# A change to a kernel

A Trainium2 kernel in Tile for eight cores. Each change is traced through the code before it is run; then its result is given, and at the end why.

## The inputs

From the reference program:

~~~python
D_MODEL = 1024
BATCH = 1
SEQ = 512
DEPTH = 2
CHUNK = 64
ROPE_THETA = 10000.0
EPS = 1e-6
NEG = -1e30
N_BRANCH = 3
A_HEADS = 8
A_KV_HEADS = 2
A_HEAD_DIM = 64
A_WINDOW = 128
A_WIN_CHUNKS = A_WINDOW // CHUNK
A_WIDTH = A_HEADS * A_HEAD_DIM
A_KV_WIDTH = A_KV_HEADS * A_HEAD_DIM
B_HEADS = 4
B_KEY_DIM = 64
B_VAL_DIM = 128
B_GATE_RANK = 16
B_GATE_TAU = 16.0
B_KW = B_HEADS * B_KEY_DIM
B_WIDTH = B_HEADS * B_VAL_DIM
C_HEADS = 8
C_Q_RANK = 256
C_KV_RANK = 128
C_NOPE = 64
C_ROPE = 32
C_V = 64
C_WIDTH = C_HEADS * C_V
Q_BLOCK = 128
IN_SIZES = (
    A_WIDTH, A_KV_WIDTH, A_KV_WIDTH, A_WIDTH,
    B_KW, B_KW, B_WIDTH, B_GATE_RANK, B_WIDTH,
    C_Q_RANK, C_KV_RANK, C_ROPE, C_WIDTH,
    N_BRANCH * D_MODEL,
)
IN_WIDTH = sum(IN_SIZES)
kernel_name = "hybrid_swa_gla_mla_gated_merge"
_drawn_inputs = setup_float32
def setup_float32(seed: int = 0) -> dict:
    key = jax.random.key(0)
    ks = jax.random.split(key, 18)
    f32 = jnp.float32
    def nrm(k, shape, scale):
        return jax.random.normal(k, shape, f32) * scale
    return {
        "x": nrm(ks[0], (BATCH, SEQ, D_MODEL), 1.0),
        "norm_g": 1.0 + nrm(ks[1], (DEPTH, D_MODEL), 0.02),
        "w_in": nrm(ks[2], (DEPTH, D_MODEL, IN_WIDTH), D_MODEL ** -0.5),
        "a_sinks": nrm(ks[3], (DEPTH, A_HEADS), 0.5),
        "w_oa": nrm(ks[4], (DEPTH, A_WIDTH, D_MODEL), A_WIDTH ** -0.5),
        "w_alpha": nrm(ks[5], (DEPTH, B_GATE_RANK, B_KW), B_GATE_RANK ** -0.5),
        "b_alpha": nrm(ks[6], (DEPTH, B_KW), 0.1),
        "b_head_g": 1.0 + nrm(ks[7], (DEPTH, B_VAL_DIM), 0.02),
        "w_ob": nrm(ks[8], (DEPTH, B_WIDTH, D_MODEL), B_WIDTH ** -0.5),
        "cq_g": 1.0 + nrm(ks[9], (DEPTH, C_Q_RANK), 0.02),
        "w_uq": nrm(ks[10], (DEPTH, C_Q_RANK, C_HEADS * (C_NOPE + C_ROPE)), C_Q_RANK ** -0.5),
        "ckv_g": 1.0 + nrm(ks[11], (DEPTH, C_KV_RANK), 0.02),
        "w_ukv": nrm(ks[12], (DEPTH, C_KV_RANK, C_HEADS * (C_NOPE + C_V)), C_KV_RANK ** -0.5),
        "w_oc": nrm(ks[13], (DEPTH, C_WIDTH, D_MODEL), C_WIDTH ** -0.5),
        "w_out": nrm(ks[14], (DEPTH, D_MODEL, D_MODEL), D_MODEL ** -0.5),
        "final_g": 1.0 + nrm(ks[15], (D_MODEL,), 0.02),
    }
def setup_float32(seed=0):
    import zlib
    import numpy as np
    out = dict(_drawn_inputs(seed))
    spreads = {}
    factors = {'norm_g': 2.807,
     'a_sinks': 64.0,
     'b_alpha': 2.679,
     'b_head_g': 6.168,
     'cq_g': 8.0,
     'ckv_g': 8.0,
     'final_g': 8.214}
    for name, (base, spread) in spreads.items():
        noise = np.random.default_rng([zlib.crc32(name.encode()), seed]).standard_normal(out[name].shape)
        drawn = base * np.exp(spread * noise) if base else spread * noise
        out[name] = __import__('jax').numpy.asarray(drawn.astype(out[name].dtype))
    for name, factor in factors.items():
        out[name] = (out[name] * factor).astype(out[name].dtype)
    return out
def setup_inputs():
    return {k: jnp.asarray(v).astype(jnp.bfloat16) for k, v in setup_float32(0).items()}
~~~

## The kernel

This version passes the check below. Parts that the changes do not touch are left out, as marked.

~~~python
import numpy as np
from einops import rearrange as _er
from concourse import mybir, bass
F32 = mybir.dt.float32
F16 = mybir.dt.float16
BF = mybir.dt.bfloat16
ACT = mybir.ActivationFunctionType
ALU = mybir.AluOpType
AX = mybir.AxisListType
GROUPS = [list(range(8))]
EPS = 1e-6
SEQ, DM, L = 512, 1024, 2
O_QA, O_KA, O_VA, O_GA = 0, 512, 640, 768
O_QB, O_KB, O_VB, O_AB, O_GB = 1280, 1536, 1792, 2304, 2320
O_CL, O_GC, O_MG = 2832, 3248, 3760
SC_A = 64.0 ** -0.5
SC_C = 96.0 ** -0.5
def input_shard_spec():
    ax = ("core_a", "core_b", "hbm")
    return {
        "x": (None, ax, None),
        "w_oa": (None, None, ax),
        "w_ob": (None, None, ax),
        "w_oc": (None, None, ax),
        "w_out": (None, None, ax),
    }
def _tables():
    pos = np.arange(SEQ, dtype=np.float32)
    def ang(dim):
        inv = np.float32(10000.0) ** (-np.arange(0, dim, 2, dtype=np.float32) / np.float32(dim))
        return pos[:, None] * inv[None, :].astype(np.float32)
# ... lines 32 to 63 left out
    return cmat, cs_a, tc_rows, kr_rows, msk, sel.reshape(1024, 512)
class _K:
    pass
class View:
    def __init__(s, tile, idx, chain):
        s.tile, s.idx, s.chain = tile, idx, chain
    @property
    def shape(s):
        return s.idx.shape
    def __getitem__(s, i):
        return View(s.tile, s.idx[i], s.chain + (("__getitem__", (i,), {}),))
    def rearrange(s, p, **kw):
        return View(s.tile, _er(s.idx, p, **kw), s.chain + (("rearrange", (p,), kw),))
    def unsqueeze(s, d):
        return View(s.tile, np.expand_dims(s.idx, d), s.chain + (("unsqueeze", (d,), {}),))
    def broadcast_to(s, sh):
        return View(s.tile, np.broadcast_to(s.idx, tuple(sh)), s.chain + (("broadcast_to", (sh,), {}),))
    def mask(s):
        m = np.zeros(s.tile.cells, bool)
        m[s.idx[::16].ravel()] = True
        return m
    def real(s):
        r = s.tile.get()
        for name, a, kw in s.chain:
            r = getattr(r, name)(*a, **kw)
        return r
class LTile(View):
    def __init__(s, shape, dt, name, pool=None, tag=None, real=None, ready=0.0):
        f = int(np.prod(shape[1:]))
        idx = ((np.arange(shape[0]) // 32)[:, None] * f + np.arange(f)[None, :]).reshape(shape)
        View.__init__(s, s, idx, ())
        s.cells = ((shape[0] - 1) // 32 + 1) * f
        s.dims, s.dt, s.name, s.pool, s.tag, s.ready = shape, dt, name, pool, tag, ready
        s.obj, s.log, s.ops, s.bank = real, [], [], None
    def get(s):
        if s.obj is None:
            tag = f"bank{s.bank}" if s.pool.psum else s.tag
            s.obj = s.pool.p.tile(s.dims, s.dt, name=s.name, tag=tag)
        return s.obj
def _real(a):
    return a.real() if isinstance(a, View) else a
class Op:
    def __init__(s, eng, fn, reads, writes, cost):
        s.eng, s.fn, s.reads, s.writes, s.cost = eng, fn, reads, writes, cost
        s.deps, s.succ, s.tbl, s.lat, s.tail = set(), [], None, None, 0.0
def _dsize(dt):
    return 4 if dt == F32 else 2
def _cost(eng, meth, out, ins_, kw):
    n = int(np.prod(out.shape[1:]))
    if eng == "PE":
        n = int(np.prod(out.shape[1:]))
        c = max(0.07, n * 0.00055)
        return c * (3 if any(_dsize(v.tile.dt) == 4 for v in ins_) else 1)
    src = max([n] + [int(np.prod(v.shape[1:])) for v in ins_])
    if eng == "ACT":
        return 0.052 + src / 1200.0 + (0.09 if kw.get("accum_out") is not None else 0.0)
    if eng == "DVE":
        slow = any(_dsize(v.tile.dt) == 4 for v in ins_ + [out] if int(np.prod(v.shape[1:])) > 1)
        if meth == "reciprocal":
            return 0.1
        if slow:
            return 0.07 + src / 960.0
        return 0.07 + src / (960.0 if meth == "scalar_tensor_tensor" else 1920.0)
    if meth == "tensor_tensor" and kw.get("_pow"):
        return 0.35 + 0.16 * n
    return 0.12 + src / 520.0
LTile.pool_psum = property(lambda s: s.pool is not None and s.pool.psum)
LAT = 0.2
class _Pool:
    def __init__(s, p, psum):
        s.p, s.psum = p, psum
class _Eng:
    def __init__(s, g, eng, real):
        s.g, s.eng, s.real_eng = g, eng, real
    def __getattr__(s, meth):
        def call(*a, **kw):
            out = a[0] if a else kw["out"]
            writes = [out] + ([kw["accum_out"]] if kw.get("accum_out") is not None else [])
            reads = [v for v in list(a[1:]) + [kw[x] for x in kw if x not in ("out", "accum_out")] if isinstance(v, View)]
            ckw = dict(kw)
            if any(v is ALU.pow for v in a):
                ckw["_pow"] = True
            cost = _cost(s.eng, meth, out, reads, ckw)
            def fn():
                getattr(s.real_eng, meth)(*[_real(v) for v in a], **{x: _real(kw[x]) for x in kw})
            op = Op(s.eng, fn, reads, writes, cost)
            f = [v for v in a if v in (ACT.Softplus, ACT.Exp, ACT.Tanh)] if s.eng == "ACT" else []
            op.tbl = ("sp" if f[0] == ACT.Softplus else "exp") if f else None
            s.g.add(op)
        return call
class Graph:
    def __init__(g, tc, sb, ps):
        g.tc, g.nc = tc, tc.nc
        g.sb, g.pp = _Pool(sb, False), _Pool(ps, True)
        g.ops, g.tags = [], {}
        g.vector = _Eng(g, "DVE", g.nc.vector)
        g.scalar = _Eng(g, "ACT", g.nc.scalar)
        g.tensor = _Eng(g, "PE", g.nc.tensor)
        g.gpsimd = _Eng(g, "POOL", g.nc.gpsimd)
        g.loads, g.iters = [], 30
    def wrap(g, tile, shape, dt, name, ready=0.0):
        return LTile(shape, dt, name, real=tile, ready=ready)
    def tile(g, shape, dt, name, tag=None):
        t = LTile(shape, dt, name, pool=g.sb, tag=tag or name)
        g.tags.setdefault(t.tag, []).append(t)
        return t
    def ps(g, shape, dt=F32, name="ps"):
        return LTile(shape, dt, name, pool=g.pp)
    def add(g, op):
        op.i = len(g.ops)
        g.ops.append(op)
        op.ready0 = 0.0
        for kind, views in (("r", op.reads), ("w", op.writes)):
            for v in views:
                t = v.tile
                op.ready0 = max(op.ready0, t.ready)
                if t.obj is None and op not in t.ops:
                    t.ops.append(op)
                m = v.mask()
                for o, om, ok in t.log:
                    if o is not op and (kind == "w" or ok == "w") and (m & om).any():
                        op.deps.add(o)
        if op.eng == "PE":
            t = op.writes[0].tile
            if getattr(t, "last_pe", None) is not None:
                op.deps.add(t.last_pe)
            t.last_pe = op
        for kind, views in (("r", op.reads), ("w", op.writes)):
            for v in views:
                v.tile.log.append((op, v.mask(), kind))
    def send(g, dst, src, name, after=(), **pat):
        n = int(np.prod(src.shape)) * _dsize(src.tile.dt)
        a2a = "rearrange" in pat
        seg = n // src.shape[0] // (8 if a2a else 1)
        bts = n if a2a else 8 * n
        cost = bts / 360e3 * (2 if seg < 512 else 1)
        def fn():
            d = dst.real()
            with g.tc.collective(replica_groups=GROUPS, shared_outs=[d], sems=1, stream=name) as cc:
                c = cc.remote_dma_broadcast_einops(d, src.real(), remote_sem=cc.sems[0], **pat)
                cc.wait_inc(cc.sems[0], c, acquire=[d])
        trig = Op("POOL", fn, [src], [dst], 0.1)
        g.add(trig)
        trig.deps.update(after)
        op = Op("DMA", lambda: None, [], [dst], cost)
        op.lat = 0.4
        g.add(op)
        return trig
    def load(g, dst, src):
        n = int(np.prod(dst.shape))
        last = int(dst.shape[-1])
        if last == int(dst.tile.dims[-1]):
            last = n // int(dst.shape[0])
        b = _dsize(dst.tile.dt)
        op = Op("DMA", lambda: g.nc.sync.dma_start(out=dst.real(), in_=src), [], [dst], n * b / 360e3 * (2 if last * b < 512 else 1))
        op.lat = 0.9
        g.add(op)
        if g.loads:
            op.deps.add(g.loads[-1])
        g.loads.append(op)
        op.ready0 = 1.2 + 0.37 * len(g.loads)
    def store(g, dst, src):
        op = Op("SP", lambda: g.nc.sync.dma_start(out=dst, in_=src.real()), [src], [], 0.8)
        op.tail = 2.0
        g.add(op)
    def forward(g):
        for o in g.ops:
            o.left = len(o.deps)
            o.rt = o.ready0
        for t in g.ptiles:
            t.remaining = len(t.ops)
            t.bank = None
        free, tbl = dict.fromkeys(("PE", "ACT", "DVE", "POOL", "DMA", "SP"), 0.0), None
        bank_free = [0.0] * 8
        bank_owner = [None] * 8
        avail = [o for o in g.ops if o.left == 0]
        mk = 0.0
        count = 0
        while avail:
            best = None
            open_banks = [bank_free[b] for b in range(8) if bank_owner[b] is None]
            bmin = min(open_banks) if open_banks else None
            for o in avail:
                st = o.rt
                f = free[o.eng]
                if f > st:
                    st = f
                if o.ptile is not None and o.ptile.bank is None:
                    if bmin is None:
# ... lines 253 to 279 left out
            for x in o.succ:
                r = end + _lat(o, x)
                if r > x.rt:
                    x.rt = r
                x.left -= 1
                if x.left == 0:
                    avail.append(x)
        assert count == len(g.ops)
        return mk
    def backward(g):
        for o in g.ops:
            o.left = len(o.succ)
            o.rt = o.tail
        free = dict.fromkeys(("PE", "ACT", "DVE", "POOL", "DMA", "SP"), 0.0)
        avail = [o for o in g.ops if o.left == 0]
        while avail:
            best = None
            for o in avail:
                st = max(o.rt, free[o.eng])
                key = (int(st / 0.03), -o.end, -o.i)
                if best is None or key < best[0]:
                    best = (key, o, st)
            _, o, st = best
            o.pr = st + o.cost
            free[o.eng] = o.pr
            avail.remove(o)
            for d in o.deps:
                d.rt = max(d.rt, o.pr + _lat(d, o))
                d.left -= 1
                if d.left == 0:
                    avail.append(d)
    def save(g, mk):
        g.best = mk
        for o in g.ops:
            o.keep = (o.st, o.end, o.pr)
        for t in g.ptiles:
            t.keep = t.bank
    def emit(g):
        ops = g.ops
        for tag, ts in g.tags.items():
            for a, b in zip(ts, ts[1:]):
                for o in b.ops:
                    o.deps.update(x for x in a.ops if x is not o)
        for o in ops:
            o.deps = {d for d in o.deps if d.i < o.i}
            for d in o.deps:
                d.succ.append(o)
        g.ptiles = []
        for o in ops:
            o.ptile = next((v.tile for v in o.writes if v.tile.pool_psum), None)
            o.pall = {v.tile for v in o.reads + o.writes if v.tile.pool_psum}
            for t in o.pall:
                if t not in g.ptiles:
                    g.ptiles.append(t)
        for o in reversed(ops):
            o.pr = o.cost + max([o.tail] + [x.pr + _lat(o, x) for x in o.succ])
        g.best = None
        rng = np.random.default_rng(7)
        for it in range(g.iters):
            mk = g.forward()
            if mk is not None and (g.best is None or mk < g.best):
                g.save(mk)
            if mk is None or it % 5 == 4:
                z = rng.standard_normal(len(ops)) * 0.6
                for o, e in zip(ops, z):
                    o.pr = o.keep[2] + e
            else:
                g.backward()
        for o in ops:
            o.st, o.end, o.pr = o.keep
        for t in g.ptiles:
            t.bank = t.keep
        done = set()
        for o in sorted(ops, key=lambda o: (o.st, o.i)):
            assert all(d in done for d in o.deps)
            done.add(o)
            o.fn()
def _lat(a, b):
    if a.lat is not None:
        return 0.0 if b.eng == "DMA" else a.lat
    if a.eng == "POOL" and b.eng == "DMA" and a.cost == 0.1:
        return 0.7
    if b.eng == "DMA":
        return 0.3
    if a.eng == b.eng:
        return {"PE": 0.0, "ACT": 0.05, "DVE": 0.1, "POOL": 0.05}.get(a.eng, 0.0)
    return LAT
def kernel(tc, ins, outs):
    nc = tc.nc
    k = _K()
    k.tc, k.nc, k.ins, k.outs = tc, nc, ins, outs
    pid = nc.sync.partition_id()
    k.pid = pid
# ... lines 373 to 378 left out
    d_sel = nc.inline_tensor(sel, name="c_sel")
    with (
        tc.sbuf_pool(name="cst", bufs=1) as cst,
        tc.sbuf_pool(name="wts", bufs=1) as wts,
        tc.sbuf_pool(name="act", bufs=1) as act,
        tc.sbuf_pool(name="tmp", bufs=2) as tmp,
        tc.psum_pool(name="psum", bufs=1) as psp,
    ):
        g = k.g = Graph(tc, act, psp)
# ... lines 388 to 390 left out
        def const(shape, dt, name, ready=2.0):
            t = cst.tile(shape, dt, name=name)
            return g.wrap(t, shape, dt, name, ready)
        def setup(shape, dt, name, val):
            v = const(shape, dt, name, 3.0)
            nc.gpsimd.memset(v.real(), val)
            return v
        k.nc = g
        W = [_K() for _ in range(L)]
        k.cm = const([128, 386], F16, "cm", 2.8)
        nc.scalar.dma_start(out=k.cm.real(), in_=d_cmat[:, :])
        k.xo_rows = const([128, 1024], BF, "xo_rows")
        k.vecs = const([22, 128], BF, "vecs")
# ... lines 404 to 435 left out
        k.msk = const([2, 512], BF, "msk")
        g.gpsimd.tensor_copy(k.msk[:], k.mskf[:])
        k.ident = k.cm[:, 0:128]
        E = mybir.EngineType
        k.idb = g.tile([128, 128], BF, "idb")
        g.vector.tensor_copy(k.idb[:], k.ident)
        k.idf = g.tile([128, 128], F32, "idf")
        g.vector.tensor_copy(k.idf[:], k.ident)
        k.dup = g.tile([64, 128], F32, "dup")
        k.stk = g.tile([128, 64], F32, "stk")
        for h in range(2):
            g.gpsimd.tensor_copy(k.dup[:, 64 * h:64 * h + 64], k.cm[0:64, 0:64])
            r = slice(64 * h, 64 * h + 64)
            g.gpsimd.tensor_copy(k.stk[r, :], k.cm[r, 64 * h:64 * h + 64])
        Layer(k, W, 0).run()
        k.sel = const([128, 4, 128], F32, "sel")
# ... lines 452 to 463 left out
        Layer(k, W, 1).run()
        with tc.manual_schedule(engines={E.PE, E.Activation, E.DVE, E.Pool}):
            g.emit()
def wsrc(k, l, off, n):
    return k.ins["w_in"][l, :, off:off + n].rearrange("(k p) c -> p k c", p=128)
def wdyn(k, l, off, n):
    return k.ins["w_in"][l, :, bass.ds(off, n)].rearrange("(k p) c -> p k c", p=128)
def wtile(k, shape, name, tag=None):
    return k.g.tile(shape, BF, name, tag)
def load_clat(k, W, l):
    w = W[l]
    w.cl = wtile(k, [128, 8, 416], f"wcl{l}", "wcl")
    src = wsrc(k, l, O_CL, 416)
    for h in range(2):
        k.g.load(w.cl[:, 4 * h:4 * h + 4, :], src[:, 4 * h:4 * h + 4, :])
def load_tm(k, W, l):
    w, ld, pid = W[l], k.g.load, k.pid
    w.tm = wtile(k, [128, 8, 272], f"wtm{l}", "wtm")
    h, s = pid // 2, pid % 2
    ld(w.tm[:, :, 256:272], wsrc(k, l, O_AB, 16))
    ld(w.tm[:, :, 0:64], wdyn(k, l, O_KB + h * 64, 64))
    ld(w.tm[:, :, 64:128], wdyn(k, l, O_VA + (pid // 4) * 64, 64))
    ld(w.tm[:, :, 128:192], wdyn(k, l, O_VB + h * 128 + (1 - s) * 64, 64))
    ld(w.tm[:, :, 192:256], wdyn(k, l, O_VB + pid * 64, 64))
    w.wal = wtile(k, [17, 64], f"wal{l}")
    ld(w.wal[0:16, :], k.ins["w_alpha"][l, :, bass.ds(h * 64, 64)])
    ld(w.wal[16:17, :], k.ins["b_alpha"][l:l + 1, bass.ds(h * 64, 64)])
def load_fm(k, W, l, t):
    w, ld, pid = W[l], k.g.load, k.pid
    if not hasattr(w, "fm"):
        w.fm = [None] * 3
    w.fm[t] = wtile(k, [128, 8, 128], f"wfm{l}{t}", f"wfm{t}")
    a, b = [
        (O_QA + pid * 64, O_KA + (pid // 4) * 64),
        (O_GA + pid * 64, O_GB + pid * 64),
        (O_QB + (pid // 2) * 64, O_GC + pid * 64),
    ][t]
    ld(w.fm[t][:, :, 0:64], wdyn(k, l, a, 64))
    ld(w.fm[t][:, :, 64:128], wdyn(k, l, b, 64))
def load_c(k, W, l):
    w, nc, ld, pid = W[l], k.nc, k.g.load, k.pid
    w.uq = wtile(k, [128, 2, 128], f"wuq{l}")
    ld(w.uq[:, :, 0:96], k.ins["w_uq"][l, :, bass.ds(pid * 96, 96)].rearrange("(k p) c -> p k c", p=128))
    nc.gpsimd.tensor_copy(w.uq[:, :, 96:112], w.uq[:, :, 80:96])
    nc.gpsimd.tensor_copy(w.uq[:, :, 112:128], w.uq[:, :, 64:80])
    w.ukv = wtile(k, [128, 128], f"wukv{l}")
    ld(w.ukv[:], k.ins["w_ukv"][l, :, bass.ds(pid * 128, 128)])
    w.sink = wtile(k, [128, 1], f"sink{l}")
    ld(w.sink[:], k.ins["a_sinks"][l:l + 1, bass.ds(pid, 1)].broadcast_to([128, 1]))
    w.sinkf = k.g.tile([128, 2], F32, f"sinkf{l}")
    nc.gpsimd.tensor_copy(w.sinkf[:, 0:1], w.sink[:])
    nc.gpsimd.tensor_scalar(w.sinkf[:, 1:2], w.sink[:], -1.0, 0.0, ALU.mult, ALU.add)
def load_mg(k, W, l):
    w, ld, pid = W[l], k.g.load, k.pid
    w.mg = wtile(k, [128, 3, 8, 128], f"wmg{l}")
    for b in range(3):
        ld(w.mg[:, b], wdyn(k, l, O_MG + b * 1024 + pid * 128, 128))
def load_o(k, W, l):
    w, ld = W[l], k.g.load
    w.o = []
    for n in ("w_oa", "w_ob", "w_oc"):
        t = wtile(k, [128, 4, 128], f"{n}{l}")
        ld(t[:], k.ins[n][l].rearrange("(q b) c -> q b c", b=4))
        w.o.append(t)
def load_out(k, W, l):
    w = W[l]
    w.out = wtile(k, [128, 8, 128], f"wout{l}")
    k.g.load(w.out[:], k.ins["w_out"][l].rearrange("(q b) c -> q b c", b=8))
def prsq(k, out, src, n):
    k.nc.gpsimd.tensor_tensor(out, src, k.nh[0:src.shape[0], 0:n], ALU.pow)
class Layer:
    def __init__(s, k, W, l):
        s.k, s.w, s.l, s.nc, s.ps = k, W[l], l, k.nc, k.ps
        s.mgi = 0
        s.m = []
    def t(s, shape, dt, name, tag=None):
        return s.k.g.tile(shape, dt, name, tag)
    def first(s):
        k, nc = s.k, s.nc
        s.rstd = s.t([128, 2], F32, "rstd_own")
        ss = s.t([128, 4], F32, "ss_own")
        junk = s.t([128, 1024], BF, "junk_own")
        s.own = s.t([128, 8, 128], F16, "xo16")
        tt = s.t([128, 8, 64], F32, "xog")
        xs = s.t([128, 8, 64], BF, "xs")
        hs = s.t([128, 64, 8], F16, "hs")
        px = s.ps([128, 8, 64], BF, "px")
        pv = s.ps([128, 22], BF, "pv")
        pn = s.ps([128, 8, 64], F32, "pn")
        nc.scalar.activation(junk[:, 0:512], k.xo_rows[:, 0:512], ACT.Square, scale=1.0 / 32.0, accum_out=ss[:, 0:1])
        nc.vector.scalar_tensor_tensor(
            junk[:, 512:1024], k.xo_rows[:, 512:1024], 1.0 / 1024.0, k.xo_rows[:, 512:1024], ALU.mult, ALU.mult,
            accum_out=ss[:, 1:2],
        )
        nc.tensor.transpose(pv[:], k.vecs[:], k.idb[0:22, 0:22])
        for j in range(8):
            nc.tensor.transpose(px[:, j, :], k.xo_rows[0:64, j * 128:(j + 1) * 128], k.idb[0:64, 0:64])
        nc.vector.tensor_scalar(ss[:, 2:3], ss[:, 0:1], ss[:, 1:2], EPS, ALU.add, ALU.add)
        prsq(k, s.rstd[:, 0:1], ss[:, 2:3], 1)
        k.vt = s.t([128, 22], F32, "vt")
        nc.vector.tensor_copy(k.vt[:], pv[:])
        g = k.vt[:, 0:8].unsqueeze(2).broadcast_to([128, 8, 64])
        nc.vector.tensor_tensor(tt[:], px[:], g, ALU.mult)
        nc.scalar.copy(s.own[:, :, 0:64], tt[:])
        dg = s.t([64, 64], F16, "dg64")
        nc.vector.tensor_scalar(dg[:], k.cm[0:64, 0:64], s.rstd[0:64, 0:1], None, ALU.mult)
        for j in range(8):
            nc.tensor.matmul(pn[:, j, :], k.xo_rows[0:64, j * 128:(j + 1) * 128], dg[:], start=True, stop=True)
        hv = hs[:].rearrange("p t j -> p j t")
        nc.vector.tensor_tensor(hv, pn[:], g, ALU.mult)
        s.hT = s.t([128, 512, 8], F16, "hT")
        k.xT = s.t([128, 512], BF, "xT")
        nc.scalar.copy(xs[:], px[:])
        nc.vector.tensor_tensor(s.own[:, :, 64:128], tt[:], s.own[:, :, 0:64], ALU.subtract)
        k.g.send(s.hT[:].rearrange("p t j -> p (t j)"), hs[:].rearrange("p t j -> p (t j)"), "h", repeat="R p f -> S p (R f)")
        k.g.send(k.xT[:], xs[:].rearrange("p j t -> p (j t)"), "xT", rearrange="R p (S f) -> S p (R f)")
        k.lg = s.t([128, 2, 3], F32, "lg")
        nc.gpsimd.tensor_copy(k.lg[:, :, 0:2], k.vt[:, 16:20].rearrange("p (l k) -> p l k", l=2))
        nc.gpsimd.tensor_copy(k.lg[:, :, 2:3], k.vt[:, 20:22].unsqueeze(2))
        pv2 = s.ps([128, 32], BF, "pv2")
        nc.tensor.transpose(pv2[:], k.vecs2[:], k.idb[0:32, 0:32])
        k.vt2 = s.t([128, 32], F32, "vt2")
        nc.vector.tensor_copy(k.vt2[:], pv2[:])
        k.bg = s.t([128, 2], F32, "bg")
        nc.gpsimd.tensor_copy(k.bg[64:128, :], k.vt2[64:128, 0:2])
        nc.gpsimd.tensor_tensor(s.rstd[:, 1:2], s.rstd[:, 0:1], s.rstd[:, 0:1], ALU.mult)
    def rt1(s):
        k, nc = s.k, s.nc
        v = s.t([128, 8], F32, "rtv")
        s.rt = s.t([128, 4], F32, "rtok")
        nc.vector.tensor_reduce(v[:, 0:4], k.ssg[:].rearrange("p r i -> p i r"), AX.X, ALU.add)
        nc.vector.tensor_scalar(v[:, 4:8], v[:, 0:4], 1.0, EPS, ALU.mult, ALU.add)
        prsq(k, s.rt[:], v[:, 4:8], 4)
    def rt2(s):
        k, nc = s.k, s.nc
        p = s.ps([128, 1], F32, "pro")
        for i in range(4):
            nc.tensor.matmul(p[:], k.sel[:, i, :], s.rt[:, i:i + 1], start=i == 0, stop=i == 3)
        s.rstd = s.t([128, 2], F32, "rstd_own")
        nc.vector.tensor_copy(s.rstd[:, 0:1], p[:])
        nc.vector.tensor_tensor(s.rstd[:, 1:2], s.rstd[:, 0:1], s.rstd[:, 0:1], ALU.mult)
    def rt3(s):
        k, nc = s.k, s.nc
        dg = s.t([128, 4, 128], F16, "rdg", "odg")
        p = s.ps([128, 512], F32, "prb")
        s.rbc = s.t([128, 512], F16, "rbc")
        for i in range(4):
            if i % 2:
                nc.vector.tensor_scalar(dg[:, i, :], k.ident, s.rt[:, i:i + 1], None, ALU.mult)
            else:
                nc.scalar.activation(dg[:, i, :], k.ident, ACT.Copy, scale=s.rt[:, i:i + 1])
        for i in range(4):
            nc.tensor.matmul(p[:, 128 * i:128 * i + 128], k.ones[:], dg[:, i, :], start=True, stop=True)
        nc.scalar.copy(s.rbc[:], p[:])
        s.hT = s.t([128, 8, 512], F16, "hT1", "hT")
        for j in range(8):
            e = nc.gpsimd if j >= 6 else nc.vector
            e.tensor_tensor(
                s.hT[:, j, :].rearrange("p (h t) -> p h t", h=2), k.xg_all[:, :, j, :],
                s.rbc[:].rearrange("p (h t) -> p h t", h=2), ALU.mult,
            )
    def clat_mm(s):
        s.pcl = s.ps([128, 416], F32, "pcl")
        for j in range(8):
            s.nc.tensor.matmul(s.pcl[:], s.own[:, j, :], s.w.cl[:, j, :], start=j == 0, stop=j == 7)
    def clat_norm(s):
        k, nc, p, lat = s.k, s.nc, s.pcl, s.k.latf
# ... lines 631 to 639 left out
        nc.tensor.matmul(pv[:], k.dup[:], sq[:], start=True, stop=True)
        nc.vector.tensor_scalar(var[:], pv[:], s.rstd[:, 1:2], EPS, ALU.mult, ALU.add)
        prsq(k, f[:], var[:], 2)
        kc = s.t([128, 32], F32, "krc")
        kx = s.t([128, 32], F32, "krx")
        nc.gpsimd.tensor_tensor(kc[:], krs[:], k.krt[:, 0:32], ALU.mult)
        nc.gpsimd.tensor_tensor(kx[:, 0:16], krs[:, 16:32], k.krt[:, 32:48], ALU.mult)
        nc.gpsimd.tensor_tensor(kx[:, 16:32], krs[:, 0:16], k.krt[:, 48:64], ALU.mult)
        nc.gpsimd.tensor_tensor(lat[:, 448:480], kc[:], kx[:], ALU.add)
        nc.gpsimd.tensor_tensor(lat[:, 480:512], kc[:], kx[:], ALU.add)
        s.ldg = s.t([128, 2, 64], F32, "ldg")
        for h in range(2):
# ... lines 652 to 670 left out
    def lhs(s, i, j):
        if s.l == 0:
            return s.hT[:, i * 128:(i + 1) * 128, j]
        return s.k.xg_all[:, i // 2, j, (i % 2) * 128:(i % 2) * 128 + 128]
    def mov(s, j):
        return s.hT[:, :, j] if s.l == 0 else s.hT[:, j, :]
    def tm_mm(s, i):
        k, nc, l = s.k, s.nc, s.l
        if i == 0:
            s.tm = s.t([128, 4, 272], F16, "tm")
            s.ptm = [None] * 4
        p = s.ptm[i] = s.ps([128, 272], F32, "ptm")
        for j in range(8):
            nc.tensor.matmul(p[:], s.lhs(i, j), s.w.tm[:, j, :], start=j == 0, stop=j == 7)
    def tm_ev(s, i):
        sc = 1.0 if s.l == 0 else s.rt[:, i:i + 1]
        s.nc.scalar.activation(s.tm[:, i, :], s.ptm[i][:], ACT.Copy, scale=sc)
    def fm(s, wt, name):
        p = s.ps([128, 512], F32, name)
        for j in range(8):
            s.nc.tensor.matmul(p[:], wt[:, j, :], s.mov(j), start=j == 0, stop=j == 7)
        return p
    def g_ab(s):
        k, nc = s.k, s.nc
        pa = s.ps([16, 512], F16, "pab")
        for i in range(4):
            nc.tensor.transpose(pa[:, i * 128:(i + 1) * 128], s.tm[:, i, 256:272], k.ident)
        nc.vector.tensor_copy(k.abT[0:16, :], pa[:])
    def g_z(s):
        k, nc = s.k, s.nc
        pz = s.ps([128, 256], F32, "pz")
        for i in range(4):
            nc.tensor.matmul(pz[:, i * 64:(i + 1) * 64], k.abT[:, i * 128:(i + 1) * 128], s.w.wal[:], start=True, stop=True)
        s.la = s.t([128, 256], F16, "la")
        nc.scalar.activation(s.la[:], pz[:], ACT.Softplus, scale=-1.0)
    def g_dec(s):
        k, nc = s.k, s.nc
        pd = s.ps([128, 264], F32, "pd")
        nc.tensor.matmul(pd[:, 0:256], k.cm[:, 256:384], s.la[:], start=True, stop=True)
        for i in range(4):
            nc.tensor.matmul(pd[0:64, 256 + 2 * i:258 + 2 * i], s.la[:, i * 64:(i + 1) * 64], k.cm[:, 384:386], start=True, stop=True)
        ex = s.t([128, 4, 64], F16, "ex")
        nc.scalar.activation(ex[:].rearrange("p a b -> p (a b)"), pd[:, 0:256], ACT.Exp, scale=-1.0 / 16.0)
        s.dec = s.t([64, 8], F32, "dec")
        nc.scalar.activation(s.dec[:], pd[0:64, 256:264], ACT.Exp, scale=-1.0 / 16.0)
        s.kd = s.t([128, 4, 64], F16, "kd")
        nc.vector.tensor_tensor(s.kd[:], s.tm[:, :, 0:64], ex[:], ALU.mult)
    def g_ds(s):
        s.pe = [s.ps([64, 4, 128], F32, "pds0"), s.ps([64, 4, 128], F32, "pds1")]
        s.st = s.t([64, 8, 128], F16, "st")
        for i in range(4):
            for h in range(2):
                r = slice(64 * h, 64 * h + 64)
                s.nc.tensor.matmul(s.pe[h][:, i, :], s.kd[r, i, :], s.tm[r, i, 128:256], start=True, stop=True)
    def g_scan(s, c0, c1):
        nc = s.nc
        for c in range(c0, c1):
            if c == 0:
                nc.vector.tensor_copy(s.st[:, 0, :], s.pe[0][:, 0, :])
            else:
                nc.vector.scalar_tensor_tensor(
                    s.st[:, c, :], s.st[:, c - 1, :], s.dec[:, c:c + 1], s.pe[c % 2][:, c // 2, :], ALU.mult, ALU.add
                )
    def g_q(s):
        s.qb = s.t([64, 512], F16, "qb")
        s.nc.scalar.copy(s.qb[:], s.pg1[0:64, :])
    def g_out(s):
        nc = s.nc
        po = s.ps([128, 4, 128], F32, "pob")
        for c in range(8):
            b = 64 * (c % 2)
            nc.tensor.matmul(po[b:b + 64, c // 2, :], s.qb[:, 64 * c:64 * c + 64], s.st[:, c, :], start=True, stop=True)
        junk = s.t([128, 128], BF, "gjunk")
        s.oss = s.t([128, 4], F32, "oss")
        for i in range(4):
            nc.scalar.activation(junk[:], po[:, i, :], ACT.Square, scale=0.125 * 128.0 ** -0.5, accum_out=s.oss[:, i:i + 1])
        s.ot = s.t([128, 4, 64], F16, "ot")
        nc.scalar.activation(s.ot[:], po[:, :, 64:128], ACT.Copy, scale=0.125)
    def g_ss(s):
        k, nc = s.k, s.nc
        var = s.t([128, 4], F32, "ovar")
        nc.vector.tensor_scalar(var[:], s.oss[:], 1.0, EPS, ALU.mult, ALU.add)
        s.ors = s.t([128, 4], F32, "ors")
        prsq(k, s.ors[:], var[:], 4)
    def g_y(s):
        k, nc = s.k, s.nc
        dg = s.t([128, 4, 128], F16, "odg")
        pb = s.ps([128, 512], F32, "pbc")
        for i in range(4):
            if i % 2:
                nc.vector.tensor_scalar(dg[:, i, :], k.ident, s.ors[:, i:i + 1], None, ALU.mult)
            else:
                nc.scalar.activation(dg[:, i, :], k.ident, ACT.Copy, scale=s.ors[:, i:i + 1])
        for i in range(4):
            nc.tensor.matmul(pb[64:128, 128 * i:128 * i + 128], s.ot[:, i, :], dg[:, i, :], start=True, stop=True)
        yb = s.t([128, 512], F16, "yb")
        nc.vector.scalar_tensor_tensor(
            yb[64:128], pb[64:128, :], k.bg[64:128, s.l:s.l + 1], s.sg0[64:128], ALU.mult, ALU.mult
        )
        s.ysb = s.send_ys(yb, 64, "b")
    def a_rope1(s):
        k, nc = s.k, s.nc
        s.mc = s.t([128, 512], F16, "mc")
        s.ms = s.t([128, 512], F16, "msn")
        qk = s.t([128, 512], F16, "qkraw")
        nc.scalar.copy(qk[:], s.pqk[:])
        nc.vector.tensor_tensor(s.mc[:], qk[:], k.csa[:, 0:512], ALU.mult)
        nc.gpsimd.tensor_tensor(s.ms[:], qk[:], k.csa[:, 512:1024], ALU.mult)
    def a_rope2(s):
        k, nc = s.k, s.nc
        s.qk = []
        for t in range(2):
            p = s.ps([64, 512], F32, "prot")
            nc.tensor.matmul(p[:], k.cm[:, 64 * t:64 * t + 64], s.mc[:], start=True, stop=False)
            nc.tensor.matmul(p[:], k.cm[:, 128 + 64 * t:192 + 64 * t], s.ms[:], start=False, stop=True)
            r = s.t([64, 512], F16, f"rope{t}")
            nc.scalar.activation(r[:], p[:], ACT.Copy, scale=SC_A if t == 0 else 1.0)
            s.qk.append(r)
    def a_s(s):
        k, nc = s.k, s.nc
        q, kk = s.qk
        s.pss = [s.ps([128, 2, 256], F32, "psa0"), s.ps([128, 2, 256], F32, "psa1")]
        for i in range(4):
            o = s.pss[i // 2][:, i % 2, :]
            m = k.msk[:, 320:512] if i == 0 else k.msk[:, 128:320]
            nc.tensor.matmul(o[:, 0:192], k.msk[:, 0:128], m, start=True, stop=False)
            if i == 0:
                nc.tensor.matmul(o[:, 64:192], q[:, 0:128], kk[:, 0:128], start=False, stop=True)
            else:
                nc.tensor.matmul(
                    o[:, 0:192], q[:, 128 * i:128 * i + 128], kk[:, 128 * i - 64:128 * i + 128], start=False, stop=True
                )
    def a_max(s):
        nc, w = s.nc, s.w
        s.nm = s.t([128, 4], F32, "anm")
        for t in range(2):
            nc.vector.tensor_reduce(s.nm[:, 2 * t:2 * t + 2], s.pss[t][:, :, 0:192], AX.X, ALU.max, negate=True)
        nc.vector.tensor_scalar(s.nm[:], s.nm[:], w.sinkf[:, 1:2], None, ALU.min)
    def a_exp(s):
        nc, w, P = s.nc, s.w, s.k.P
        es = s.t([128, 4], F32, "aes")
        den = s.t([128, 4], F32, "aden")
        for i in range(4):
            nc.scalar.activation(
                P[:, i, 64:256], s.pss[i // 2][:, i % 2, 0:192], ACT.Exp, bias=s.nm[:, i:i + 1], accum_out=den[:, i:i + 1]
            )
        nc.scalar.activation(es[:], s.nm[:], ACT.Exp, bias=w.sinkf[:, 0:1])
        s.es, s.den = es, den
    def a_diag(s):
        k, nc = s.k, s.nc
        nc.vector.tensor_tensor(s.den[:], s.den[:], s.es[:], ALU.add)
        rd = s.t([128, 4], F32, "ard")
        nc.vector.reciprocal(rd[:], s.den[:])
        s.adg = s.t([128, 4, 128], F16, "adg")
        for i in range(4):
            if i % 2:
                nc.vector.tensor_scalar(s.adg[:, i, :], k.ident, rd[:, i:i + 1], None, ALU.mult)
            else:
                nc.scalar.activation(s.adg[:, i, :], k.ident, ACT.Copy, scale=rd[:, i:i + 1])
    def a_pt(s):
        nc, P = s.nc, s.k.P
        ppt = [s.ps([128, 2, 256], F32, "ppa0"), s.ps([128, 2, 256], F32, "ppa1")]
        s.PT = s.t([128, 4, 256], F16, "aPT")
        for t in range(2):
            for i in (2 * t, 2 * t + 1):
                o = ppt[t]
                nc.tensor.matmul(o[:, i % 2, 0:128], P[:, i, 0:128], s.adg[:, i, :], start=True, stop=True)
                nc.tensor.matmul(o[:, i % 2, 128:256], P[:, i, 128:256], s.adg[:, i, :], start=True, stop=True)
            nc.scalar.copy(s.PT[:, 2 * t:2 * t + 2, :], ppt[t][:])
    def a_pv(s):
        nc = s.nc
        s.poa = s.ps([64, 512], F32, "poa")
        for i in range(4):
            o = s.poa[:, 128 * i:128 * i + 128]
            nc.tensor.matmul(o, s.tm[:, i, 64:128], s.PT[:, i, 128:256], start=True, stop=i == 0)
            if i:
                nc.tensor.matmul(o, s.tm[:, i - 1, 64:128], s.PT[:, i, 0:128], start=False, stop=True)
    def a_y(s):
        ya = s.t([64, 512], F16, "ya")
        s.nc.vector.tensor_tensor(ya[:], s.poa[:], s.sg0[0:64, :], ALU.mult)
        s.ysa = s.send_ys(ya, 0, "a")
    def gate_ab(s):
        nc, z = s.nc, s.pg0
        th = s.t([128, 512], F16, "thab")
        s.sg0 = s.t([128, 512], F16, "sgab")
        nc.scalar.activation(th[:], z[:], ACT.Tanh, scale=0.5)
        nc.vector.scalar_tensor_tensor(s.sg0[:], th[:], 1.0, z[:], ALU.add, ALU.mult)
    def gate_c(s):
        nc = s.nc
        z = s.pg1[64:128, :]
        th = s.t([128, 512], F16, "thc")
        s.sg1 = s.t([128, 512], F16, "sgc")
        nc.scalar.activation(th[64:128, :], z, ACT.Tanh, scale=0.5)
        nc.vector.scalar_tensor_tensor(s.sg1[64:128, :], th[64:128, :], 1.0, z, ALU.add, ALU.mult)
    def send_ys(s, y, base, name):
        dst = s.t([128, 4, 512], F16, f"ys{name}")
        s.k.g.send(dst[:], y[base:base + 64, :], "ys" + name, repeat="R (a b) f -> S (R a) b f", sizes={"b": 4})
        return dst
    def c_k(s):
        nc, lat, w = s.nc, s.lat, s.w
        pk = s.ps([64, 512], F32, "pk")
        for h in range(2):
            nc.tensor.matmul(pk[:], w.ukv[:, 0:64], lat[:, :, h, 128:192], start=h == 0, stop=h == 1)
        s.pk3 = pk[:].rearrange("p (r t) -> p r t", t=64)
    def c_q(s):
        k, nc, lat, w = s.k, s.nc, s.lat, s.w
        s.pq = s.ps([128, 512], F32, "pqc")
        n = 0
        for h in range(2):
            for t in range(2):
                nc.tensor.matmul(s.pq[:], w.uq[:, t, :], lat[:, :, h, 64 * t:64 * t + 64], start=n == 0, stop=n == 3)
                n += 1
        s.qf = s.t([128, 512], F32, "qf")
    def c_qk(s):
        k, nc = s.k, s.nc
        for h in range(2):
            c, r = slice(256 * h, 256 * h + 256), slice(4 * h, 4 * h + 4)
            nc.vector.tensor_tensor(s.qf[:, c], s.pq[:, c], k.tct[:, c], ALU.mult)
            nc.scalar.copy(s.kT[0:64, r, :], s.pk3[:, r])
    def c_v(s):
        nc, lat, w = s.nc, s.lat, s.w
        pv = s.ps([128, 4, 64], F32, "pvv")
        for r in range(8):
            b = 64 * (r % 2)
            for h in range(2):
                nc.tensor.matmul(pv[b:b + 64, r // 2, :], lat[:, r, h, 128:192], w.ukv[:, 64:128], start=h == 0, stop=h == 1)
        s.vc = s.t([128, 4, 64], F16, "vc")
        nc.scalar.copy(s.vc[:], pv[:])
# ... lines 899 to 913 left out
    def c_max(s, i):
        n = 128 * (i + 1)
        s.nc.vector.tensor_reduce(s.cnm[:, i:i + 1], s.sc[i][:, 0:n], AX.X, ALU.max, negate=True)
    def c_exp(s, i):
        n = 128 * (i + 1)
        s.nc.scalar.activation(
            s.cP[i][:, 0:n], s.sc[i][:, 0:n], ACT.Exp, bias=s.cnm[:, i:i + 1], accum_out=s.cden[:, i:i + 1]
        )
    def c_diag(s, i):
        nc = s.nc
        nc.vector.reciprocal(s.cden[:, 4 + i:5 + i], s.cden[:, i:i + 1])
        if i < 2:
            nc.vector.tensor_scalar(s.cdg[:, i, :], s.k.ident, s.cden[:, 4 + i:5 + i], None, ALU.mult)
        else:
            nc.scalar.activation(s.cdg[:, i, :], s.k.ident, ACT.Copy, scale=s.cden[:, 4 + i:5 + i])
    def c_pt(s, i, eng):
        nc = s.nc
        n = 128 * (i + 1)
        pt = s.ps([128, 512], F32, "ptc")
        for j in range(i + 1):
            nc.tensor.matmul(pt[:, 128 * j:128 * j + 128], s.cP[i][:, 128 * j:128 * j + 128], s.cdg[:, i, :], start=True, stop=True)
        if eng:
            nc.vector.tensor_copy(s.cPT[i][:, 0:n], pt[:, 0:n])
        else:
            nc.scalar.copy(s.cPT[i][:, 0:n], pt[:, 0:n])
    def c_pv(s, i):
        if i == 0:
            s.poc = [s.ps([128, 256], F32, "poc0"), None]
        if i == 2:
            s.poc[1] = s.ps([128, 256], F32, "poc1")
        o = s.poc[i // 2][64:128, 128 * (i % 2):128 * (i % 2) + 128]
        for j in range(i + 1):
            s.nc.tensor.matmul(o, s.vc[:, j, :], s.cPT[i][:, 128 * j:128 * j + 128], start=j == 0, stop=j == i)
    def c_y(s, h):
        yc = s.t([128, 256], F16, f"yc{h}")
        s.nc.vector.tensor_tensor(yc[64:128, :], s.poc[h][64:128, :], s.sg1[64:128, 256 * h:256 * h + 256], ALU.mult)
        s.k.g.send(s.ysc[:, h], yc[64:128, :], f"ysc{h}", repeat="R (a b) f -> S (R a) b f", sizes={"b": 4})
    def mg(s, n):
        for _ in range(n):
# ... lines 953 to 958 left out
            if j == 7:
                t = s.t([128, 512], F16, f"m{b}")
                s.nc.scalar.activation(t[:], s.pmg[:], ACT.Tanh, scale=0.5)
                s.m.append(t)
            s.mgi += 1
    def z_ab(s, b):
# ... lines 965 to 969 left out
        t = s.t([128, 512], F16, f"t{b}", f"t{b}")
        nc.vector.scalar_tensor_tensor(t[:], s.m[b][:], 1.0, p[:], ALU.add, ALU.mult)
        if b == 0:
            s.t0 = t
        else:
            s.t1 = s.t([128, 512], F16, "t01")
            nc.vector.tensor_tensor(s.t1[:], s.t0[:], t[:], ALU.add)
    def z_c(s, h):
        nc = s.nc
        hs = slice(256 * h, 256 * h + 256)
        p = s.ps([128, 256], F32, "pzc")
        for c in range(4):
            nc.tensor.matmul(p[:], s.w.o[2][:, c, :], s.ysc[:, h, c, :], start=c == 0, stop=c == 3)
        t = s.t([128, 256], F16, f"tc{h}")
        nc.vector.scalar_tensor_tensor(t[:], s.m[2][:, hs], 1.0, p[:], ALU.add, ALU.mult)
        y = s.t([128, 256], F16, f"y{h}")
        nc.vector.tensor_tensor(y[:], s.t1[:, hs], t[:], ALU.add)
        s.k.g.send(s.y_all[:, h], y[:], f"y{h}", repeat="R (a b) f -> S (R a) b f", sizes={"b": 8})
    def w_out(s, h):
        k, nc = s.k, s.nc
        hs = slice(256 * h, 256 * h + 256)
        p = s.ps([128, 256], F32, "pxn")
        for b in range(8):
            nc.tensor.matmul(p[:], s.w.out[:, b, :], s.y_all[:, h, b, :], start=b == 0, stop=b == 7)
        nc.vector.scalar_tensor_tensor(s.xn[:, hs], p[:], 0.25, k.xT[:, hs], ALU.mult, ALU.add)
        nc.scalar.activation(s.xg[:, hs], s.xn[:, hs], ACT.Copy, scale=k.vt2[:, 2:3])
        nc.scalar.activation(s.xsq[:, hs], s.xn[:, hs], ACT.Square, scale=1.0 / 32.0)
        nc.vector.scalar_tensor_tensor(s.xl[:, hs], s.xn[:, hs], k.vt2[:, 2:3], s.xg[:, hs], ALU.mult, ALU.subtract)
        for i in (2 * h, 2 * h + 1):
            nc.tensor.matmul(s.pxs[:, i:i + 1], s.xsq[:, 128 * i:128 * i + 128], k.onesb[:], start=True, stop=True)
        after = []
        if h == 1:
            ssr = s.t([128, 4], F32, "ssr")
            nc.vector.tensor_copy(ssr[:], s.pxs[:])
            for t, src in ((0, s.xg), (1, s.xl)):
                after.append(k.g.send(k.own[:, :, 64 * t:64 * t + 64], src[:], f"own{t}", rearrange="R p (S f) -> S p R f"))
            after.append(k.g.send(k.ssg[:], ssr[:], "ssg", repeat="R p f -> S p R f"))
        k.g.send(k.xg_all[:, h], s.xg[:, hs], f"xg{h}", after, repeat="R p f -> S p R f")
    def xtok(s):
        k, nc = s.k, s.nc
        pxt = s.ps([128, 512], F32, "pxt")
        for i in range(4):
            nc.tensor.transpose(pxt[:, 128 * i:128 * i + 128], k.xn[:, 128 * i:128 * i + 128], k.idf[:])
        k.xt = s.t([128, 4, 128], F32, "xtok")
        nc.scalar.copy(k.xt[:].rearrange("p a b -> p (a b)"), pxt[:])
    def fin_send(s, h):
        k, nc = s.k, s.nc
        p = s.ps([128, 2, 128], F32, "pxf")
        for i in range(2):
            for b in range(8):
                nc.tensor.matmul(p[:, i, :], s.y_all[:, h, b, 128 * i:128 * i + 128], s.w.out[:, b, :], start=b == 0, stop=b == 7)
        xf = s.t([128, 2, 128], F32, f"xf{h}")
        nc.vector.scalar_tensor_tensor(xf[:], p[:], 0.25, k.xt[:, 2 * h:2 * h + 2, :], ALU.mult, ALU.add)
        snd = s.t([128, 256], F16, f"snd{h}")
        ssv = s.t([128, 2], F32, f"ssv{h}")
        for i in range(2):
            junk = s.t([128, 128], BF, f"fj{i}")
            nc.scalar.activation(junk[:], xf[:, i, :], ACT.Square, scale=1.0 / 32.0, accum_out=ssv[:, i:i + 1])
        nc.vector.tensor_tensor(
            snd[:].rearrange("p (i c) -> p i c", i=2), xf[:], k.fg[:].unsqueeze(1).broadcast_to([128, 2, 128]), ALU.mult
        )
        o = k.g.send(s.fss[:, h], ssv[:], f"fss{h}", repeat="R p f -> S p R f")
        k.g.send(s.fin[:, h], snd[:], f"fin{h}", [o], repeat="R p f -> S p R f")
    def fin_out(s, h):
        k, nc = s.k, s.nc
        var = s.t([128, 4], F32, f"fvar{h}")
        rs = s.t([128, 2], F32, f"frs{h}")
        nc.vector.tensor_reduce(var[:, 0:2], s.fss[:, h].rearrange("p r i -> p i r"), AX.X, ALU.add)
        nc.vector.tensor_scalar(var[:, 2:4], var[:, 0:2], 1.0, EPS, ALU.mult, ALU.add)
        prsq(k, rs[:], var[:, 2:4], 2)
        for i in range(2):
            o = s.t([128, 8, 128], BF, f"fo{h}{i}", f"fo{i}")
            nc.vector.tensor_scalar(o[:], s.fin[:, h, :, 128 * i:128 * i + 128], rs[:, i:i + 1], None, ALU.mult)
            r = 256 * h + 128 * i
            k.g.store(k.outs[0][0][r:r + 128, :].rearrange("p (r c) -> p r c", r=8), o[:])
    def run(s):
        k, nc, l, w = s.k, s.nc, s.l, s.w
        if l == 0:
            s.first()
        else:
            s.own = k.own
        s.clat_mm()
        if l == 1:
            s.rt1()
        if l == 1:
            s.xtok()
        s.tm_mm(0)
        if l == 1:
            s.rt2()
        s.clat_norm()
        s.tm_mm(1)
        s.tm_ev(0)
        s.clat_send()
        s.tm_ev(1)
        s.tm_mm(2)
        if l == 1:
            s.rt3()
        s.tm_mm(3)
        s.tm_ev(2)
        s.tm_ev(3)
        s.pqk = s.fm(w.fm[0], "pqk")
        s.g_ab()
        s.a_rope1()
        s.g_z()
        s.pg0 = s.fm(w.fm[1], "pgab")
        s.a_rope2()
        s.g_dec()
        s.a_s()
        s.g_ds()
        s.c_q()
        s.c_k()
        s.c_qk()
        s.a_max()
        s.a_exp()
        s.c_s(0)
        s.c_s(1)
        s.c_max(0)
        s.c_exp(0)
# ... lines 1088 to 1098 left out
        s.c_diag(1)
        s.c_pt(0, 1)
        s.c_pt(1, 0)
        s.g_q()
        s.gate_c()
        s.ysc = s.t([128, 2, 4, 256], F16, "ysc")
        s.c_pv(0)
        s.c_pv(1)
        s.c_diag(2)
        s.c_diag(3)
        s.c_y(0)
        s.c_pt(2, 1)
        s.c_pt(3, 0)
        s.mg(4)
        s.c_pv(2)
        s.c_pv(3)
        s.c_y(1)
        s.a_diag()
        s.a_pt()
        s.gate_ab()
        s.a_pv()
        s.a_y()
        s.g_scan(0, 8)
        s.mg(4)
        s.g_out()
        s.mg(4)
        s.g_ss()
        s.mg(6)
        s.g_y()
        s.mg(6)
        s.z_ab(0)
        s.z_ab(1)
        s.y_all = s.t([128, 2, 8, 256], F16, "y_all")
        s.z_c(0)
        s.z_c(1)
        if l == 0:
            s.xn = k.xn = s.t([128, 512], F32, "xn")
            s.xg = s.t([128, 512], F16, "xg")
            s.xl = s.t([128, 512], F16, "xl")
            s.xsq = s.t([128, 512], BF, "xsq")
            k.own = s.t([128, 8, 128], F16, "xo16")
            k.ssg = s.t([128, 8, 4], F32, "ssg")
            s.pxs = s.ps([128, 4], F32, "pxs")
            k.xg_all = s.t([128, 2, 8, 256], F16, "xg_all")
            s.w_out(0)
            s.w_out(1)
        else:
            s.fin = s.t([128, 2, 8, 256], F16, "fin", "xg_all")
            s.fss = s.t([128, 2, 8, 2], F32, "fss")
            s.fin_send(0)
            s.fin_send(1)
            s.fin_out(0)
            s.fin_out(1)
~~~

## The check

Each version is built for the chip and then run in the instruction-level simulator with its race detector on. The run must end, and the outputs must be finite and agree with the reference within bounds. A version can fail by a data race, a semaphore race, a deadlock, NaN or inf, wrong values, a read of memory that it has not written, or a refusal by the build. The simulator fills memory that was never written with NaN and refuses most reads of bytes that still belong to an earlier tile. Tile gives a tile its slot at its first write; tiles of one tag take their slots in the order in which the code first writes them, while other ready work may be reordered; a deadlock over slots is found when the kernel is built.

## Change 1, to the kernel above

~~~diff
--- before.py
+++ after.py
@@ -160,7 +160,7 @@
         g.scalar = _Eng(g, "ACT", g.nc.scalar)
         g.tensor = _Eng(g, "PE", g.nc.tensor)
         g.gpsimd = _Eng(g, "POOL", g.nc.gpsimd)
-        g.loads, g.iters = [], 30
+        g.loads, g.groups, g.iters = [], [], 30
     def wrap(g, tile, shape, dt, name, ready=0.0):
         return LTile(shape, dt, name, real=tile, ready=ready)
     def tile(g, shape, dt, name, tag=None):
@@ -197,18 +197,38 @@
         seg = n // src.shape[0] // (8 if a2a else 1)
         bts = n if a2a else 8 * n
         cost = bts / 360e3 * (2 if seg < 512 else 1)
+        grp = g.groups[-1]
+        slot = len(grp.dsts)
+        grp.dsts.append(dst)
+        grp.sends.append(None)
         def fn():
-            d = dst.real()
-            with g.tc.collective(replica_groups=GROUPS, shared_outs=[d], sems=1, stream=name) as cc:
-                c = cc.remote_dma_broadcast_einops(d, src.real(), remote_sem=cc.sems[0], **pat)
-                cc.wait_inc(cc.sems[0], c, acquire=[d])
+            d, cc = dst.real(), grp.cc
+            c = cc.remote_dma_broadcast_einops(d, src.real(), remote_sem=cc.sems[slot], **pat)
+            cc.wait_inc(cc.sems[slot], c, acquire=[d])
+            grp.left -= 1
+            if grp.left == 0:
+                grp.cm.__exit__(None, None, None)
         trig = Op("POOL", fn, [src], [dst], 0.1)
         g.add(trig)
+        trig.deps.add(grp.op)
+        grp.sends[slot] = trig
         trig.deps.update(after)
         op = Op("DMA", lambda: None, [], [dst], cost)
         op.lat = 0.4
         g.add(op)
         return trig
+    def group(g, ready=0.0):
+        grp = _K()
+        grp.dsts, grp.sends = [], []
+        def fn():
+            outs = [d.real() for d in grp.dsts]
+            grp.left = len(outs)
+            grp.cm = g.tc.collective(replica_groups=GROUPS, shared_outs=outs, sems=len(outs))
+            grp.cc = grp.cm.__enter__()
+        grp.op = Op("POOL", fn, [], [], 0.1)
+        g.add(grp.op)
+        grp.op.ready0 = ready
+        g.groups.append(grp)
     def load(g, dst, src):
         n = int(np.prod(dst.shape))
         last = int(dst.shape[-1])
@@ -320,6 +340,14 @@
             for a, b in zip(ts, ts[1:]):
                 for o in b.ops:
                     o.deps.update(x for x in a.ops if x is not o)
+        for a, b in zip(g.groups, g.groups[1:]):
+            b.op.deps.update(x for x in a.sends)
+        for grp in g.groups:
+            for d in grp.dsts:
+                ts = g.tags[d.tile.tag]
+                n = ts.index(d.tile)
+                if n:
+                    grp.op.deps.update(ts[n - 1].ops)
         for o in ops:
             o.deps = {d for d in o.deps if d.i < o.i}
             for d in o.deps:
@@ -584,8 +612,6 @@
         nc.tensor.transpose(pv2[:], k.vecs2[:], k.idb[0:32, 0:32])
         k.vt2 = s.t([128, 32], F32, "vt2")
         nc.vector.tensor_copy(k.vt2[:], pv2[:])
-        k.bg = s.t([128, 2], F32, "bg")
-        nc.gpsimd.tensor_copy(k.bg[64:128, :], k.vt2[64:128, 0:2])
         nc.gpsimd.tensor_tensor(s.rstd[:, 1:2], s.rstd[:, 0:1], s.rstd[:, 0:1], ALU.mult)
     def rt1(s):
         k, nc = s.k, s.nc
@@ -765,7 +791,7 @@
             nc.tensor.matmul(pb[64:128, 128 * i:128 * i + 128], s.ot[:, i, :], dg[:, i, :], start=True, stop=True)
         yb = s.t([128, 512], F16, "yb")
         nc.vector.scalar_tensor_tensor(
-            yb[64:128], pb[64:128, :], k.bg[64:128, s.l:s.l + 1], s.sg0[64:128], ALU.mult, ALU.mult
+            yb[64:128], pb[64:128, :], k.vt2[64:128, s.l:s.l + 1], s.sg0[64:128], ALU.mult, ALU.mult
         )
         s.ysb = s.send_ys(yb, 64, "b")
     def a_rope1(s):
@@ -1044,6 +1070,7 @@
             k.g.store(k.outs[0][0][r:r + 128, :].rearrange("p (r c) -> p r c", r=8), o[:])
     def run(s):
         k, nc, l, w = s.k, s.nc, s.l, s.w
+        k.g.group()
         if l == 0:
             s.first()
         else:
@@ -1136,14 +1163,14 @@
             s.xg = s.t([128, 512], F16, "xg")
             s.xl = s.t([128, 512], F16, "xl")
             s.xsq = s.t([128, 512], BF, "xsq")
-            k.own = s.t([128, 8, 128], F16, "xo16")
+            k.own = s.t([128, 8, 128], F16, "xo16b")
             k.ssg = s.t([128, 8, 4], F32, "ssg")
             s.pxs = s.ps([128, 4], F32, "pxs")
             k.xg_all = s.t([128, 2, 8, 256], F16, "xg_all")
             s.w_out(0)
             s.w_out(1)
         else:
-            s.fin = s.t([128, 2, 8, 256], F16, "fin", "xg_all")
+            s.fin = s.t([128, 2, 8, 256], F16, "fin")
             s.fss = s.t([128, 2, 8, 2], F32, "fss")
             s.fin_send(0)
             s.fin_send(1)
~~~

### Trace

1. The hunks in order.
- `Graph.__init__`: adds `g.groups`.
- `send`: the per-send `collective(... sems=1, stream=name)` goes. Each send takes a slot in `g.groups[-1]`, uses `cc.sems[slot]`, and the last one emitted calls `__exit__`.
- `group`: a new Pool op without views. It opens one collective over all `dsts` of a layer, with `sems=len(outs)`.
- `emit`: group 1's op is put after all sends of group 0, and after the ops of the preceding tile of each destination's tag.
- `first`: removes `k.bg` and its Pool copy.
- `g_y`: scalar operand `k.vt2[64:128, s.l:s.l + 1]` instead of `k.bg`.
- `run` start: `k.g.group()`.
- `run` end: `k.own` moves from tag `xo16` to `xo16b`, and `fin` from tag `xg_all` to its own tag.

2. Does `g.groups[-1]` exist at every send? The printed sends come from `first`, `send_ys`, `c_y`, `z_c`, `w_out` and `fin_send`, all inside `run`, whose second line is now `k.g.group()`. `clat_send` is left out, but is called from `run` too. `grp.op` is added before any send of its layer, so its index is lower and the filter `d.i < o.i` keeps `trig.deps.add(grp.op)`. `grp.cc` is therefore set before any send's `fn` reads it.

3. Slots by hand.
- Layer 0, in code order: h is 0, xT is 1, then the send or sends of `clat_send` (count not printed), then ysc0, ysc1, ysa, ysb, y0, y1, xg0, own0, own1, ssg, xg1. That makes 13 plus the latent sends.
- Layer 1: latent, ysc0, ysc1, ysa, ysb, y0, y1, fss0, fin0, fss1, fin1. That makes 10 plus the latent sends.

The destination list is complete when `group`'s `fn` runs, because `fn` runs only in `emit`, after both `Layer.run()` calls. Each send captures its own `slot` and `grp` as locals of its `send` call, so there is no late-binding error. The scheduler may emit in another order than code order, but each destination keeps its own semaphore. One wait per semaphore, with the count `c` returned by its own send, leaves no second send to fill that wait.

4. When does each group close? `grp.left` starts at `len(outs)` and drops by one per emitted send. The trip that reaches 0 is the last one emitted, whichever it is. Group 1 cannot open before that: `b.op.deps.update(x for x in a.sends)` names all sends of group 0, and `sends[slot]` is filled directly after `g.add(trig)`, so no `None` remains. At emission the contexts are nested nowhere.

5. Does the early opening touch memory that still has another tile's accessors? `fn` calls `d.real()` for every destination, so each destination's `pool.tile()` call moves to the group op. The real pool `act` has `bufs=1`. For group 0 each destination must be the first tile of its tag.
- hT: the tag `hT` starts with layer 0's tile; `hT1` comes later and is not a destination.
- xT, ysa, ysb, ysc, y_all, ssg, xg_all: first users.
- `k.own`: under the old tag its predecessor would be `s.own`, read by `clat_mm` of layer 0 after the group op. That dependency would have been dropped by `d.i < o.i`. The name `xo16b` removes the predecessor, and nothing else printed uses that tag.

6. Group 1's destinations.
- ysa, ysb, ysc, y_all: the predecessors are layer 0's tiles. `grp.op.deps.update(ts[n - 1].ops)` brings in their readers: `z_ab` (partly unseen), `z_c`, `w_out`. All have lower indices than group 1's op, so the filter keeps them.
- fin: under tag `xg_all` the predecessor would be read by `lhs` and `rt3` in layer 1, after the group op. With its own tag n is 0.
- fss: one tile only.
- The latent destination: its allocation is in the left-out `clat_send`. The printed readers `c_k`, `c_q` and `c_v` of layer 0 precede group 1. The line `g.tags[d.tile.tag]` needs it to be a `Graph.tile`; the printed text does not settle this.

7. Are those predecessor lists complete? `add` appends an op to `t.ops` whenever `t.obj is None`. Pool tiles get `obj` only in `emit`, so all ops are listed, the DMA stand-ins included. `ts.index(d.tile)` compares by identity, since `LTile` defines no `__eq__`. The index found is the right one.

8. Could a peer write a destination too early? In layer 1 a peer may write ysa once this core has entered group 1. That entry comes after layer 0's readers of ysa have been emitted, and Tile tracks the slot's accessors when the new tile takes it. Peers cannot land layer 1 data in `xg_all` or `k.own`: neither is a destination in group 1. The readers in the middle of layer 1 (`lhs`, `rt3`, `clat_mm`) therefore stay undisturbed.

9. Is there a reader that runs before its data arrives while the group is open? Each send still emits `cc.wait_inc(cc.sems[slot], c, acquire=[d])` in its own `fn`. Each reader depends, through `log`, on the trigger and the DMA stand-in that write `dst`, so reads are emitted after the wait and the acquire. The longest-held case is hT: acquired at slot 0, read by `tm_mm` while group 0 is still open. `acquire=[d]` is per destination, so it does not rest on `__exit__`.

10. Can hT1 take hT's slot while group 0 still holds hT? `rt3` reads `k.xg_all[:, :, j, :]`, both halves, hence it follows xg0 and xg1. xg1 follows own0, own1 and ssg by `after`; the earlier sends precede by data. All sends of group 0 are emitted by then, so `__exit__` has been called. The suspicion falls away.

11. Is there a cycle? `emit` walks ops sorted by start and asserts `all(d in done for d in o.deps)`. Group 1's op waits only on earlier-emitted ops, and each group 0 send on group 0's op. Across cores every core runs the same order: open, sends, close, open. No core's group 1 entry is needed for a peer's group 0 send. Lower-indexed dependencies alone make the graph acyclic.

12. The scalar in `g_y`: `vt2` is F32 [128, 32], written in full by `nc.vector.tensor_copy(k.vt2[:], pv2[:])` in layer 0. The old copy took columns 0:2, so column `s.l` holds the same value. The start partition is 64, like `pb`, `sg0` and `yb`. The instruction has one PSUM tensor input, `pb`; the pointer scalar is in SBUF in the same quadrant as `sg0`, which fits the Trainium skill's VectorE rule on start quadrants. Same-engine ordering is by tracked dependency. The dropped Pool copy had only `g_y` as a printed reader.

13. Space and semaphores: `xo16b` adds 8·128·2 = 2048 bytes, `fin` 2·8·256·2 = 8192, and dropping `bg` frees its 32-byte slot. Growth is about 10 KiB per partition; the total cannot be formed. The Trainium skill gives the 256 on the core, of which some are reserved; the `sems=` of the two groups come to about two dozen in all. It does not say how long a collective may stay open.

14. Weighing: no printed line yields a race, a stale read or a cycle. The riskiest new access is the early claim of all destinations, closed by `grp.op.deps.update(ts[n - 1].ops)` together with the two tag renames, which cover exactly the tiles whose predecessors are read after the group op. What remains open is the unseen latent destination and whether the builder accepts a long-open collective. The forecast is a pass.

Verdict before the run: it passes the check (chance of passing: 76 in 100).

### Result

The version passed the check.

## Why change 1 passed

A near version deadlocked:

~~~text
concourse.bass_interp.DeadlockException: Deadlock detected!
Tile xo16_203 (needed by I-204, InstTensorCopy from kernel.py::148) is waiting for a slot of tag 'xo16' (without tag= or offset=, a tile's tag is its name) of pool 'act' (bufs=1); all of that tag's slots are held by xo16_148.
Tile wcl1_431 (needed by I-432, InstDMACopy from kernel.py::238) is waiting for a slot of tag 'wcl' of pool 'act' (bufs=1); all of that tag's slots are held by wcl0_177.
Tile wtm1_479 (needed by I-480, InstDMACopy from kernel.py::238) is waiting for a slot of tag 'wtm' of pool 'act' (bufs=1); all of that tag's slots are held by wtm0_219.
[cut]
~~~

From that version to this one:

~~~diff
--- before.py
+++ after.py
@@ -1164,5 +1164,5 @@
             s.xl = s.t([128, 512], F16, "xl")
             s.xsq = s.t([128, 512], BF, "xsq")
-            k.own = s.t([128, 8, 128], F16, "xo16")
+            k.own = s.t([128, 8, 128], F16, "xo16b")
             k.ssg = s.t([128, 8, 4], F32, "ssg")
             s.pxs = s.ps([128, 4], F32, "pxs")
~~~

The rule comes from the code and the near version's message: a `bufs=1` tag gives its one slot to the tile that takes it first, and `group` now takes every destination of a layer at once, through `outs = [d.real() for d in grp.dsts]` and `shared_outs=outs`.

The easiest place to break was `k.own`. Layer 0's group claims it before `first` writes `s.own`, whose tag is `xo16`. The guard `grp.op.deps.update(ts[n - 1].ops)` cannot help there: those ops come after the group op, so `d.i < o.i` drops them.

The tag `xo16b` keeps it right, since `k.own` no longer shares a slot with `s.own`. The near version kept `xo16`. Its message says `xo16_203` waits while `xo16_148` holds the slot. The waiting write is an `InstTensorCopy`, and the printed code writes `k.own` only through sends, so `xo16_203` is `s.own` and `xo16_148` is `k.own`. `k.own` is released only after layer 1's `clat_mm`, which needs work that starts from `s.own`. The waits for `wcl` and `wtm` are likely downstream.

The old per-send collective claimed `k.own` only after `s.own` was finished. `fin` on its own tag avoids a similar conflict with `xg_all` in layer 1, where the claim would have to wait for readers that come after the entry; that variant was not run.

For ysa, ysb, ysc and y_all the predecessors precede the group op, so the guard holds. The pass covers the simulator; a chip run was not run.

The trace in hindsight. The forecast was right. Step 5 decided it: it found that `k.own` on `xo16` would follow `s.own` and that the ordering would be dropped by `d.i < o.i`. It did not name deadlock as the outcome, which the near version shows. Step 6 applied the same test to `fin`.

One remark in step 9 is false, without effect on its conclusion: hT is not the longest-held destination. xT is claimed at the same entry and is read later, in `w_out`, and `k.own` and `xg_all` are held into layer 1. The counts hold: 13 and 10 sends without the latent ones, 2048 and 8192 bytes.

Steps 3 and 6 rested on the left-out `clat_send`, and step 6 partly on `z_ab`. The result settles, for the build and simulator, that the latent destination is accepted and that one collective may stay open across a layer.

To carry over. When several collectives are merged into one that claims all its destinations at entry, check each destination's pool tag for an earlier tile whose writers or readers come after that entry; with one buffer, such a pair can deadlock.
